# A change to a kernel

A Trainium2 kernel in raw Bass. Each change is traced through the code before it is run; then its result is given, and at the end why.

## The inputs

From the reference program:

~~~python
D_MODEL = 1024
BATCH = 1
SEQ = 512
DEPTH = 1
D_RNN = D_MODEL
N_LRU_BLOCKS = 16
LRU_BLOCK = D_RNN // N_LRU_BLOCKS
CONV_WIDTH = 4
LRU_C = 8.0
N_HEADS = 16
HEAD_DIM = 64
N_KV_GROUPS = 4
HEADS_PER_GROUP = N_HEADS // N_KV_GROUPS
D_ATTN = N_HEADS * HEAD_DIM
D_KV = N_KV_GROUPS * HEAD_DIM
CMP_LEN = 32
CMP_STRIDE = 16
CMP_HIDDEN = 256
SEL_LEN = 64
SEL_TOPK = 16
WINDOW = 512
Q_BLOCK = 64
FORCE_SCORE = 1e4
R_SEL = SEL_LEN // CMP_STRIDE
R_CMP = CMP_LEN // CMP_STRIDE
ALIBI_MAX_BIAS = 8.0
D_FF = 2816
D_PLE = 256
NORM_EPS = 1e-6
_IN_SIZES = (D_RNN, D_RNN, D_ATTN, D_KV, D_KV, D_KV, D_KV, D_KV, D_KV, 3 * N_HEADS, D_MODEL, D_MODEL)
D_IN = sum(_IN_SIZES)
IN_SPLITS = tuple(int(c) for c in np.cumsum(_IN_SIZES)[:-1])
DEPTH_2 = 2
CTX_LEN = 256
GRID_W = 64
N_HEADS_2 = 8
N_KV_HEADS = 2
GQA = N_HEADS_2 // N_KV_HEADS
ATTN_WIDTH = N_HEADS_2 * HEAD_DIM
KV_WIDTH = N_KV_HEADS * HEAD_DIM
WINDOW_2 = 128
ATTN_BLOCK = 128
ATTN_SCALE = HEAD_DIM ** -0.5
CHUNK = 128
def setup_inputs(seed=0):
    out = dict(first_inputs(seed))
    for name, value in second_inputs(seed + 1).items():
        if name != "x":
            out[name + "_2"] = value
    return out
def setup_inputs(seed=0):
    import zlib
    import numpy as np
    out = dict(_drawn_inputs(seed))
    spreads = {}
    factors = {'lru_ba': 7.438,
     'lru_bx': 5.674,
     'cmp_pos_k': 26.358,
     'cmp_pos_v': 3.229,
     'ple_b_gate': 23.205,
     'attn_sink_2': 46.497,
     'gm_bs_2': 23.555,
     'b_rg_2': 5.25,
     'b_re_2': 15.719,
     'ctx_2': 3.009}
    for name, (base, spread) in spreads.items():
        noise = np.random.default_rng([zlib.crc32(name.encode()), seed]).standard_normal(out[name].shape)
        drawn = base * np.exp(spread * noise) if base else spread * noise
        out[name] = jnp.asarray(drawn.astype(out[name].dtype))
    for name, factor in factors.items():
        out[name] = (out[name] * factor).astype(out[name].dtype)
    return out
~~~

## The kernel

This version passes the check below. Parts that the changes do not touch are left out, as marked.

~~~python
from contextlib import ExitStack, contextmanager
import itertools
import numpy as np
import concourse.bass as bass
from concourse import mybir
P = 128
F32 = mybir.dt.float32
U32 = mybir.dt.uint32
ALU = mybir.AluOpType
ACT = mybir.ActivationFunctionType
AX = mybir.AxisListType.X
D = 1024
KT = D // P
S = 512
ST = S // P
NHEAD, HD, NGRP = 16, 64, 4
# ... lines 17 to 29 left out
C = 256
T = S + C
TT = T // P
# ... lines 33 to 43 left out
        self.sem, self.base = sem, 0
    def wait(self, eng, n):
        eng.wait_ge(self.sem, n + self.base)
    def passed(self, n):
        self.base += n
class Ring:
    SLOTS, EARLY_SLOTS = 6, 4
    EARLY = 19
    WORDS = 4096
    def __init__(self, nc, ctx, chunks):
        self.buf = ctx.enter_context(nc.sbuf_tensor("weight_ring", [P, self.SLOTS, self.WORDS], F32))
        self.landed = [ctx.enter_context(nc.semaphore(f"weights_landed{s}")) for s in range(self.SLOTS)]
        self.chunks, self.loads, self.uses = chunks, 0, 0
# ... lines 57 to 68 left out
    def view(self, n, words=None):
        return self.buf[:, self.slot(n), 0:words or self.WORDS]
    def feed(self, sp, upto):
        while self.loads < min(upto, len(self.chunks)):
            n, src = self.loads, self.chunks[self.loads]
            words = int(np.prod(src.shape[1:]))
            dst = self.view(n, words)
            if len(src.shape) == 3:
                dst = dst.rearrange("p (a b) -> p a b", a=src.shape[1])
# ... lines 78 to 81 left out
    def take(self, eng, words=None, n=None):
        if n is None:
            n = self.uses
            self.uses += 1
        eng.wait_ge(self.landed[self.slot(n)], 16 * self.turn(n))
        return self.view(n, words)
    def used(self, sem, value, n=None):
        self.last_use[self.uses - 1 if n is None else n] = (sem, value)
# ... lines 90 to 94 left out
        def _(sp):
            for s in signals:
                sp.sem_inc(s.sem, 1)
# ... lines 98 to 108 left out
            def _(dve):
                c.nc.vector.memset(c.mean_w[:, :], 1.0 / D)
                if c.stat_count == 1:
                    c.nc.vector.memset(c.ones[:, :], 1.0)
                    c.nc.vector.memset(c.eps[:, :], EPS)
        yield
def project(nc, out, weights, rhs, tiles=KT):
    for k in range(tiles):
        last = nc.tensor.matmul(out, weights[:, k * P:(k + 1) * P], rhs(k), start=(k == 0), stop=(k == tiles - 1))
    return last
HALF, KH = S // 2, KT // 2
def half(h):
    return slice(h * HALF, (h + 1) * HALF)
FIRST, SIXTH, SEVENTH, FIFTH, WHOLE, FOURTH, THIRD = range(1, 8)
class Pairs:
    def __init__(self, c):
        sem = lambda n: Signal(c.sem(f"pair_{n}"))
# ... lines 126 to 149 stand in the diff
    v.tensor_tensor(f.T2, B22, f.T1, ALU.subtract)
    dve.drain()
    v.tensor_tensor(f.T4, f.T2, B21, ALU.subtract).then_inc(f.token_sums.sem, 1)
def weight_sums(c, pool, p, top, bottom):
    f, g = c.pairs, c.nc.gpsimd
    A11, A12, A21, A22 = top[:, 0:KH * P], top[:, KH * P:], bottom[:, 0:KH * P], bottom[:, KH * P:]
    if p >= 2:
        f.product.wait(pool, 7 * (p - 1))
    g.tensor_tensor(f.S1(p), A21, A22, ALU.add).then_inc(f.weight_sums.sem, 1)
    pool.drain()
    g.tensor_tensor(f.S2(p), f.S1(p), A11, ALU.subtract).then_inc(f.weight_sums.sem, 1)
    g.tensor_tensor(A21, A11, A21, ALU.subtract).then_inc(f.weight_sums.sem, 1)
    pool.drain()
# ... lines 163 to 178 stand in the diff
    if p >= 1:
        f.crossed.wait(pe, p)
# ... lines 181 to 186 stand in the diff
    product(f.bank5, f.S4(p), B22, starts=False)
def read_first(c, act, p, scale=1.0):
    f = c.pairs
    f.product.wait(act, 7 * p + FIRST)
# ... lines 191 to 215 stand in the diff
    squared, rooted, var_ready = c.ph[0], c.ph[2], c.sig("ln_var_ready")
    npiece = S // NORM_WIDTH
    cols = lambda i: slice(i * NORM_WIDTH, (i + 1) * NORM_WIDTH)
    with ExitStack() as ctx:
        SQ = ctx.enter_context(nc.sbuf_tensor("x_squared", [P, KT, S], F32))
        with nc.Block(no_gpsimd_drain=True) as block:
            @block.sync
            def _(sp):
# ... lines 224 to 226 left out
                for dst, src in c.const_loads:
                    sp.dma_start(dst, src).then_inc(c.consts_landed, 16)
# ... lines 229 to 232 left out
            def _(act):
# ... lines 234 to 237 left out
                for i in range(npiece):
                    var_ready.wait(act, i + 1)
# ... lines 240 to 242 left out
            def _(pe):
                for i in range(npiece):
                    squared.wait(pe, i + 1)
                    for k in range(KT):
                        last = nc.tensor.matmul(ps[:, i, 0:NORM_WIDTH], c.mean_w[:, :], SQ[:, k, cols(i)],
                                                start=(k == 0), stop=(k == KT - 1))
                    last.then_inc(var_ready.sem, 1)
# ... lines 250 to 262 left out
def recurrent_mixer(c):
    nc, H, Y, ps, ring = c.nc, c.H, c.Y, c.ps, c.ring
    with ExitStack() as ctx:
        def sb(name, shape):
            return ctx.enter_context(nc.sbuf_tensor(name, shape, F32))
        sem = c.sem
# ... lines 269 to 285 left out
        z_read = sem("rnn_z_read")
# ... lines 287 to 290 left out
        at = {step: p for p, step in enumerate(order)}
        after = {j: order[at["gate", j] + 1] for j in range(KT)}
# ... lines 293 to 312 left out
        with nc.Block(no_gpsimd_drain=True) as block:
            @block.gpsimd
            def _(pool):
                nc.gpsimd.memset(WG[:], 0.0).then_inc(zeroed, 1)
                for p, step in enumerate(order):
                    (n, t), (m, u) = halves(*step)
                    weight_sums(c, pool, p, wide(n)(ring.take(pool, n=n))[t], wide(m)(ring.take(pool, n=m))[u])
            @block.tensor
            def _(pe):
                for n in range(KT + 1):
                    ring.uses += 1
                def pair(step):
# ... lines 325 to 331 stand in the diff
                    if kind == "gate":
                        ring.used(f.product.sem, 7 * (at[step] + 1), n=j)
                        if j == 0:
                            pe.wait_ge(gates_w, 64)
# ... lines 336 to 341 left out
                f.whole_read.wait(pe, len(order) - 1)
# ... lines 343 to 346 left out
            def _(act):
                def copy_whole(step):
                    kind, j = step
                    f.product.wait(act, 7 * at[step] + WHOLE)
                    if kind == "conv" and j >= 2:
                        act.wait_ge(xc_ready, j - 1)
                    nc.scalar.copy(outputs(*step)[0][:, half(0)], f.bank1(at[step])).then_inc(f.whole_read.sem, 1)
# ... lines 354 to 358 left out
                nc.scalar.copy(XR[:, 0, CONV - 1:], ps[:, 7, :]).then_inc(z_read, 1)
# ... lines 360 to 388 left out
            def _(dve):
# ... lines 390 to 405 left out
                def inner(step):
                    to = outputs(*step)
# ... lines 408 to 410 left out
                def outer(step):
                    to = outputs(*step)
# ... lines 413 to 455 left out
            def _(sp):
                sp.wait_ge(zeroed, 1)
                for g, w in enumerate((c.ios["lru_wa"], c.ios["lru_wx"])):
                    for h in range(2):
                        sp.dma_start(WG[64 * h:64 * h + 64, g, :, 64 * h:64 * h + 64],
                                     w.rearrange("(t h) d e -> h d t e", h=2)[h]).then_inc(gates_w, 16)
                ring.feed(sp, ring.uses + Ring.EARLY_SLOTS)
# ... lines 463 to 468 left out
    nc, H, ps, ring, Q, KK = c.nc, c.H, c.ps, c.ring, c.Q, c.KK
    with ExitStack() as ctx:
        def sb(name, shape):
            return ctx.enter_context(nc.sbuf_tensor(name, shape, F32))
# ... lines 473 to 480 left out
        z_ready, z_read = c.att_z_ready, c.sem("att_z_read")
# ... lines 482 to 614 left out
    nc, ps, Q, H, ring = c.nc, c.ps, c.Q, c.H, c.ring
# ... lines 616 to 625 left out
            def _(sp):
                sp.dma_start(PC[:, :, :], c.ios["cmp_bias"]).then_inc(bias_in, 16)
                sp.dma_start(MASK[:, :, :], c.ios["cmp_mask"]).then_inc(mask_in, 16)
                for h in range(3):
                    sp.dma_start(c.bias[:, h, :], c.ios["causal_bias"][h]).then_inc(c.bias_in[h], 16)
# ... lines 631 to 703 left out
def done(r, tiles):
    return r == tiles
# ... lines 706 to 708 left out
    nc, ps, Q, KK = c.nc, c.ps, c.Q, c.KK
    with ExitStack() as ctx:
        def sb(name, shape):
            return ctx.enter_context(nc.sbuf_tensor(name, shape, F32))
        BIAS, bias_in, ring = c.bias, c.bias_in, c.ring
# ... lines 714 to 716 left out
        by_tile = o_read, = [c.sig("attn_o_read")]
# ... lines 718 to 732 left out
            def _(sp):
                ring.feed(sp, c.early_chunk + Ring.SLOTS)
                for h in range(3, NHEAD):
                    m_ready.wait(sp, ((h - 3) // 2 * UNITS + UNITS - 1) * 4 + (2 if (h - 3) % 2 == 0 else 4))
                    sp.dma_start(BIAS[:, h % 3, :], c.ios["causal_bias"][h]).then_inc(bias_in[h % 3], 16)
# ... lines 738 to 861 left out
        last = c.nc.tensor.matmul(out, c.mean_w[:, :], squares[:, k], start=(k == 0), stop=(k == KT - 1))
# ... lines 863 to 868 left out
        last = v.scalar_tensor_tensor(out=out[:, k], in0=src[:, k, half(h)], scalar=c.vec(gain, k),
                                      in1=c.rstd[:, half(h)], op0=ALU.mult, op1=ALU.mult)
# ... lines 871 to 876 left out
    nc, ps, ring, H, X, Y, Q = c.nc, c.ps, c.ring, c.H, c.X, c.Y, c.Q
# ... lines 878 to 881 left out
        z_ready, z_read, y_ready = (c.sig(f"project_{n}").sem for n in ("z_ready", "z_read", "added"))
        squared, rooted, finished, var_ready = c.ph[0], c.ph[2], c.ph[3], c.sig("ln_var_ready")
# ... lines 884 to 983 left out
            def _(sp):
                ring.feed(sp, ring.uses + Ring.SLOTS)
# ... lines 986 to 999 left out
    nc, ps, ring, H = c.nc, c.ps, c.ring, c.H
# ... lines 1001 to 1004 left out
        U3 = ctx.enter_context(nc.sbuf_tensor("ffn_sum3", [P, HALF], F32))
        z_ready, silu_ready, a_ready = c.sem("ffn_z_ready"), c.sem("ffn_silu_ready"), c.sem("ffn_hidden_ready")
        o_ready = c.sem("ffn_out_ready")
        cond_in, cond_silu, ada_used = c.sem("conditions_landed"), c.sem("conditions_silu"), c.sem("ada_chunks_used")
        token_sums, weight_sums, first_copied = c.pairs.token_sums, c.pairs.weight_sums, c.pairs.first_read
        diagonal, crossed = c.pairs.diagonal, c.pairs.crossed
        token_sums.passed(1)
        zeros_in = c.x_in
        squared, rooted, finished, var_ready = c.ph[0], c.ph[2], c.ph[3], c.sig("ln_var_ready")
# ... lines 1014 to 1018 left out
        at = {which: ring.uses + n for n, which in enumerate(order)}
        PLAIN = 2
        B11, B12, B21, B22 = H[:, 0:KH, half(0)], H[:, 0:KH, half(1)], H[:, KH:KT, half(0)], H[:, KH:KT, half(1)]
        scratch = out.rearrange("p k t -> p (k t)")
        T1, T2, T4 = (scratch[:, n * KH * HALF:(n + 1) * KH * HALF].rearrange("p (k t) -> p k t", k=KH) for n in range(3))
        T3 = B12
        tail = scratch[:, 3 * KH * HALF:]
        U2 = lambda p: tail[:, (p % 2) * HALF:(p % 2 + 1) * HALF]
        UP = tail[:, 2 * HALF:4 * HALF]
        slot = lambda n: c.X[:, 2 * n:2 * n + 2, S:T]
        S1, S2, S4 = (lambda p: slot(2 * p % 3)), (lambda p: slot(3)), (lambda p: slot((2 * p + 1) % 3))
        in_slot = lambda s: lambda k: s[:, k // 2, (k % 2) * P:(k % 2 + 1) * P]
        in_chunk = lambda w: lambda k: w[:, k * P:(k + 1) * P]
        COPIED, SIX, WHOLE, SEVEN, FIVE, FOUR, LAST = range(1, 8)
# ... lines 1033 to 1266 left out
def per_layer_embedding(c):
    nc, ps, ring, X = c.nc, c.ps, c.ring, c.X
    with ExitStack() as ctx:
        PT_ = ctx.enter_context(nc.sbuf_tensor("ple_p", [P, 2, S], F32))
        SG = ctx.enter_context(nc.sbuf_tensor("ple_gate", [P, KT, S], F32))
        p_in, z_ready, s_ready, t_ready, added = (c.spare.pop() for _ in range(5))
# ... lines 1273 to 1292 left out
            def _(act):
                for j in range(KT):
                    z_ready.wait(act, j + 1)
                    nc.scalar.activation(SG[:, j, :], ps[:, j % 4, :], ACT.Sigmoid, bias=c.vec("ple_b", j))\
                        .then_inc(s_ready.sem, 1)
# ... lines 1298 to 1307 left out
            def _(sp):
                sp.dma_start(PT_[:, :, :], c.ios["pT"].rearrange("(k p) t -> p k t", p=P)).then_inc(p_in.sem, 16)
                sp.dma_start(X[:, :, S:T], c.ios["ctxT"].rearrange("(k p) t -> p k t", p=P)).then_inc(c.x_in, 16)
                ring.feed(sp, ring.uses + Ring.SLOTS)
                sp.wait_ge(c.x_in, 32)
# ... lines 1313 to 1316 left out
NPIECE = 384
H2_ORDER = [h for t in range(4) for h in (t, 4 + t)]
U_AT = {0: 1, S: S + 2}
UW = T + 3
# ... lines 1321 to 1327 left out
        self.tiles = self.cols // P
# ... lines 1329 to 1336 left out
SLOTS = max(u.most * u.cap for u in UNITS)
# ... lines 1338 to 1345 left out
NK = KAT["half"].stop
# ... lines 1347 to 1350 left out
    for a, b, i, at, mask in ((0, 1, 1, 128, 0), (1, 0, 1, 128, 0), (0, 1, 2, 256, 384), (1, 0, 2, 256, 384)))
def window_steps(with_context):
# ... lines 1353 to 1355 left out
    for k, (segs, prods) in enumerate(WIN_STEPS):
        a, at = segs[0][0], 768 if k < 2 else 0
        i = ST + k // 2
        out.append((segs[:1] + [(a, i, at, 256, 384)] + segs[1:], prods + [(a, i, at, S, C)]))
    return out
def second_chunks(ios):
    out = []
    for l in range(NL):
# ... lines 1364 to 1370 stand in the diff
    return out
def expert_chunks(ios, l, e):
    at = slice(l * NEXP + e, l * NEXP + e + 1) if isinstance(e, int) else bass.ds(e + l * NEXP, 1)
    up = [ios[n][at].rearrange("e (h p c) n -> p (e h) (c n)", h=2, c=4) for n in ("w1", "w3")]
    return up + [ios["w2"][at].rearrange("e (g p c) n -> p (e g) (c n)", g=2, c=2)]
def second_setup(c):
    c.signals = {}
    c.spare = []
# ... lines 1379 to 1390 left out
        def _(dve):
            for k in range(KT):
                for v, (at, width) in enumerate(parts):
                    nc.vector.tensor_scalar(HX[:, k, at:at + width], c.X[:, k, at:at + width],
                                            c.mod[:, l, 8 * (n + 1) + k, v:v + 1], c.mod[:, l, 8 * n + k, v:v + 1],
                                            ALU.mult, ALU.add)
def mixer_inputs(c, l, HX, MIX, K, VG, parts):
    nc, ps, ring = c.nc, c.ps, c.ring
    last_layer = l == NL - 1
    whole = [(0, S)] if last_layer else [(0, NPIECE), (NPIECE, NPIECE)]
    ntok = (S if last_layer else T) // P
    with ExitStack() as ctx:
        def sb(name, shape):
            return ctx.enter_context(nc.sbuf_tensor(f"{name}_{l}", shape, F32))
        UP, CX = sb("conv_in", [P, 2, UW]), sb("conv_cx", [P, 2, T])
        COS, SIN, ROT = sb("rope_cos", [P, S]), sb("rope_sin", [P, S]), sb("rope_rot", [P, P])
        WS, BS, CW = sb("gm_w", [P, 4, P]), sb("gm_b", [P, 2, P]), sb("conv2_w", [P, 2, 3])
        BN, MV, RV = sb("gm_bn", [P, TT, 6]), sb("gm_mean_var", [P, TT, 2]), sb("gm_rstd", [P, TT, 2])
        consts, z_ready, z_read = c.sig("stage_transfers_landed"), c.sig("mix2_z_ready"), c.sig("mix2_z_read")
        nat_ready, nat_read = c.sig("mix2_nat_ready"), c.sig("mix2_nat_read")
# ... lines 1411 to 1438 stand in the diff
                    n = NPIECE if i < ntok else P
                    for k in range(KT):
# ... lines 1441 to 1482 stand in the diff
                    sp.dma_start(dst, c.ios[src]).then_inc(consts.sem, 16)
                sp.dma_start(WS[:, :, :], c.ios["gm_w"][l]).then_inc(consts.sem, 16)
                sp.dma_start(BS[:, :, :], c.ios["gm_b"][l]).then_inc(consts.sem, 16)
                sp.dma_start(CW[:, :, :], c.ios["conv2"][l]).then_inc(consts.sem, 16)
                ring.feed(sp, ring.uses + Ring.SLOTS)
            @block.scalar
            def _(act):
                for i in range(TT):
                    nat_ready.wait(act, i + 1)
                    last = nc.scalar.copy(VG[:, i, 0:P], ps[:, 4 + i % 2, 0:P])
# ... lines 1493 to 1515 stand in the diff
                nat_read.wait(dve, TT)
                for i in range(ntok):
                    v.bn_stats(BN[:, i, :], VG[:, i, P:])
                dve.drain()
                for i in range(ntok):
                    v.bn_aggr(MV[:, i, :], BN[:, i, :])
                dve.drain()
# ... lines 1523 to 1583 stand in the diff
    width = T if l < NL - 1 else S
    with ExitStack() as ctx:
        def sb(name, shape):
            return ctx.enter_context(nc.sbuf_tensor(f"{name}_{l}", shape, F32))
        MASK, SINK, LEAST = sb("win_mask", [P, 1024]), sb("win_sink", [P, H2]), sb("win_minus_sink", [P, H2])
        PR, PT = sb("win_probs", [P, 2, 1408]), sb("win_turned", [P, 2, 1408])
        NM, RS, ES, SC = (sb(f"win_{n}", [P, 2, 4]) for n in ("negmax", "sum", "sink_exp", "scale"))
        SUNK = sb("win_step_sinks", [P, 4, len(plan), len(plan[0][0])])
        consts, sunk = c.sig("win_consts_landed"), c.sig("attn_pool_done")
# ... lines 1593 to 1612 left out
        with nc.Block(no_gpsimd_drain=True) as block:
            @block.sync
            def _(sp):
                sp.dma_start(MASK[:, :], c.ios["win_mask"]).then_inc(consts.sem, 16)
                sp.dma_start(SINK[:, :], c.ios["sink"][l]).then_inc(consts.sem, 16)
# ... lines 1618 to 1731 left out
    nc, ps, ring = c.nc, c.ps, c.ring
    with ExitStack() as ctx:
        Z = ctx.enter_context(nc.sbuf_tensor(f"mix2_out_{l}", [P, 4, S], F32))
        z_ready, z_read, added = c.sig("project_z_ready"), c.sig("project_z_read"), c.sig("project_added")
        pieces = [(k, v, at, n) for k in range(KT) for v, (at, n) in enumerate(parts)]
# ... lines 1737 to 1762 left out
            def _(dve):
                for u, (tile, v, at, n) in enumerate(pieces):
                    z_read.wait(dve, u + 1)
                    x = c.X[:, tile, at:at + n]
                    nc.vector.scalar_tensor_tensor(out=x, in0=x, scalar=ALPHA, in1=Z[:, u % 4, 0:n],
                                                   op0=ALU.mult, op1=ALU.add).then_inc(added.sem, 1)
            @block.sync
            def _(sp):
                ring.feed(sp, ring.uses + Ring.SLOTS)
# ... lines 1772 to 1774 left out
    nc, ps, X = c.nc, c.ps, c.X
# ... lines 1776 to 1779 left out
    squared, var_ready = c.sig("ln_squared"), c.sig("ln_var_ready")
# ... lines 1781 to 1789 left out
        def sb(name, shape):
            c.stat_count = c.stat_count + 1
            return ctx.enter_context(nc.sbuf_tensor(f"{name}{c.stat_count}", shape, F32))
        VAR = sb("ln_var", [P, 2, T])
        HX, l, which = modulated
# ... lines 1795 to 1797 left out
        scale_of = lambda k, i: c.mod[:, l, 8 * (which + 1) + k, group(i):group(i) + 1]
# ... lines 1799 to 1906 left out
        def sb(name, shape):
            return ctx.enter_context(c.nc.sbuf_tensor(f"{name}_{l}", shape, F32))
# ... lines 1909 to 1913 left out
        self.consts = c.sig("route_consts_landed")
# ... lines 1915 to 1917 left out
        for dst, src in ((self.WR[:, :, :], ios["w_router"][self.l].rearrange("(k p) n -> p k n", p=P)),
                         (self.BR[:, :], ios["b_router"][self.l]), (self.TRI[:, :], ios["earlier"]),
                         (self.K32[:, :], ios["router_consts"][self.l]), (self.IDS[:, :], ios["token_ids"][self.l])):
            sp.dma_start(dst, src).then_inc(self.consts.sem, 16)
def route(c, l, router, R, nt):
    nc, ps, units_of = c.nc, c.ps, UNITS[l]
    cap, nblk, steps = units_of.cap, units_of.most, units_of.steps
    with ExitStack() as ctx:
        def sb(name, shape, dt=F32):
            return ctx.enter_context(nc.sbuf_tensor(f"{name}_{l}", shape, dt))
# ... lines 1928 to 1949 left out
            def _(sp):
                for b in range(3):
                    router.stored[b].wait(sp, 16 * len(range(b, nt, 3)))
# ... lines 1953 to 1987 left out
            def _(act):
                to_exp.wait(act, 1)
                nc.scalar.activation(GE[:, 0:nt, :], GE[:, 0:nt, :], ACT.Exp)
                nc.scalar.activation(V1[:, 3, 0, 0:nt], V1[:, 2, 0, 0:nt], ACT.Exp).then_inc(exped.sem, 1)
# ... lines 1992 to 2080 left out
                v.scalar_tensor_tensor(out=single, in0=units, scalar=1.0, in1=const("inner"), op0=ALU.is_le, op1=ALU.mult)
# ... lines 2082 to 2086 left out
                v.tensor_tensor(several, const("inner"), single, ALU.subtract)
# ... lines 2088 to 2185 left out
                v.tensor_scalar(R.index[:, 0:nblk], ps[:, 5, 0:nblk], const("half"), None, ALU.add).then_inc(placed.sem, 1)
# ... lines 2187 to 2210 left out
        def sb(name, shape, dt, ctx=ctx):
            return ctx.enter_context(c.nc.sbuf_tensor(f"{name}_{l}", shape, dt))
        self.slot, self.gate = sb("slots", [P, 2, TT], U32), sb("expert_gates", [P, 2, TT], F32)
# ... lines 2214 to 2219 left out
    nc, ps, ring = c.nc, c.ps, c.ring
    units = UNITS[l]
    cap, groups, cols, tiles = units.cap, units.groups, units.cols, units.tiles
    quarters, hidden_rows = groups == 4, slice(0, 2 * units.cap)
    with ExitStack() as ctx:
        def sb(name, shape, dt=F32):
            return ctx.enter_context(nc.sbuf_tensor(f"{name}_{l}", shape, dt))
# ... lines 2227 to 2424 left out
                def place(parts):
                    at = slice(parts[0] * Ring.WORDS // 4, (parts[-1] + 1) * Ring.WORDS // 4)
                    last = v.tensor_copy(THIRD[:, 0, at], THIRD[:, 3, at])
                    if parts[-1] == 3:
                        last.then_inc(third_copied.sem, 1)
# ... lines 2430 to 2491 left out
    nc, ps, X = c.nc, c.ps, c.X
# ... lines 2493 to 2498 left out
    turned, added = c.sig("combine_turned"), c.sig("combine_added")
    mean_ready, centred = c.sig("ln_mean_ready"), c.sig("ln_centred")
    squared, var_ready = c.sig("ln_squared"), c.sig("ln_var_ready")
    rooted, scaled, shifted = c.ph[1], c.ph[2], c.ph[3]
    with ExitStack() as ctx:
        def sb(name, shape):
            c.stat_count = c.stat_count + 1
            return ctx.enter_context(nc.sbuf_tensor(f"{name}{c.stat_count}", shape, F32))
# ... lines 2507 to 2514 left out
        scale_of = lambda k, i: c.mod[:, to, 8 * (which + 1) + k, group(i):group(i) + 1]
# ... lines 2516 to 2651 left out
        def _(dve):
            nc.vector.memset(c.mean_w[:, :], 1.0 / D)
    def sb(name, shape, l, stack):
        return stack.enter_context(nc.sbuf_tensor(f"{name}_{l}", shape, F32))
    def mixer_buffers(l):
        outer, inner = ExitStack(), ExitStack()
# ... lines 2658 to 2662 left out
        parts = both if l < NL - 1 else seq
# ... lines 2664 to 2694 left out
def second_arrays(np_, a, arrays, tiles):
# ... lines 2696 to 2717 left out
    consts = np_.zeros((NL, P, NK), np_.float32)
# ... lines 2719 to 2754 left out
    def tiles(name, at, n):
        return ios[name][at:at + n].rearrange("t p w -> p t w")
# ... lines 2757 to 2768 left out
def build_program(nc, ios):
    with ExitStack() as ctx:
        c = Core()
        c.nc, c.ios = nc, ios
        def sb(name, shape, dt=F32):
            return ctx.enter_context(nc.sbuf_tensor(name, shape, dt))
        def sem(name):
            return ctx.enter_context(nc.semaphore(name))
        c.sem = sem
        c.sb = sb
        c.ring = Ring(nc, ctx, chunk_list(ios))
        c.ps = ctx.enter_context(nc.psum_tensor("psum", [P, 8, 512], F32))
# ... lines 2781 to 2786 left out
        c.att_z_ready, c.gm_ready = sem("att_z_ready"), sem("attn_gates_projected")
        c.w2_landed, c.out_read, c.x_in = sem("cmp_w2_landed"), sem("ffn_out_read"), sem("context_landed")
        c.ph = [Signal(sem(f"{name}")) for name in
                ("stage_squares_or_tiles", "stage_partial_sums", "stage_means", "stage_inverse")]
        c.const_loads = [(c.ident[:, :], ios["ident"]), (c.vecs[:, :, :], ios["vecs"])]
# ... lines 2792 to 2797 stand in the diff
            c.H = fsb("normed", [P, KT, S])
            with ExitStack() as mixers:
                c.Y = fsb("mixed", [P, KT, S], mixers)
                with stat_buffers(c):
# ... lines 2802 to 2826 left out
    def tiles(w):
        k, f = w.shape
        return _np.ascontiguousarray(w.reshape(k // P, P, f // P, P).transpose(2, 1, 0, 3)).reshape(f // P, P, k)
# ... lines 2830 to 2893 left out
~~~

## The check

Each version is built for the chip and then run in the instruction-level simulator with its race detector on. The run must end, and the outputs must be finite and agree with the reference within bounds. A version can fail by a data race, a semaphore race, a deadlock, NaN or inf, wrong values, a read of memory that it has not written, or a refusal by the build. The simulator fills memory that was never written with NaN and refuses most reads of bytes that still belong to an earlier tile. The race detector takes semaphore waits and drains, with what follows from them, as order. Queue order serves between TensorE's matmuls and transposes, except in the row-tile case below; on another engine it does not order a compute instruction's write after an earlier compute instruction's read, whatever the distance. It also counts as data races, when nothing orders them, two engines on one PSUM bank and 32-partition quadrant, reads included; two matmuls from different row tiles of one tiling mode into one bank and quadrant; and two Pool instructions in which different Q7 cores both read or both write the same 16 partitions, the cores being counted from each operand's start partition. A wait on an engine's compute instruction covers its earlier compute instructions. Most reads of SBUF or PSUM bytes last written under another tensor's name are refused, padding included.

## Change 1, to the kernel above

~~~diff
--- before.py
+++ after.py
@@ -126,24 +126,32 @@
         self.product, self.token_sums, self.weight_sums = sem("products"), sem("token_sums"), sem("weight_sums")
         self.first_read, self.whole_read = sem("first_read"), sem("whole_read")
         self.diagonal, self.crossed = sem("diagonal"), sem("crossed")
-        spare, ps = c.ring.buf[:, Ring.EARLY_SLOTS:, :], c.ps
-        sums = spare[:, 1, :].rearrange("p (n k t) -> p n k t", n=4, k=KH)
-        self.T1, self.T2, self.T3, self.T4 = (sums[:, n] for n in range(4))
-        piece = lambda at, n: spare[:, 0, at:at + n]
-        self.S1, self.S2, self.S4 = (lambda p, n=n: piece((3 * (p % 2) + n) * KH * P, KH * P) for n in range(3))
-        self.U2 = lambda p: piece(6 * KH * P + (p % 2) * HALF, HALF)
-        self.U3 = piece(6 * KH * P + 2 * HALF, HALF)
-        self.bank6, self.bank7, self.bank5, self.bank4 = (ps[:, n, 0:HALF] for n in range(4))
-        self.bank1 = lambda p: ps[:, 4 + p % 2, 0:HALF]
+    def place(self, c, width, first_banks, banks, sums, weights, outer, inner):
+        self.width, self.depth = width, len(first_banks)
+        self.tight = banks[0] == banks[3]
+        self.bank1 = lambda p: c.ps[:, first_banks[p % len(first_banks)], 0:width]
+        self.bank6, self.bank7, self.bank5, self.bank4 = (c.ps[:, n, 0:width] for n in banks)
+        self.T1, self.T2, self.T3, self.T4 = sums
+        self.S1, self.S2, self.S4 = (lambda p, n=n: weights[(3 * p + n) % len(weights)] for n in range(3))
+        self.U2, self.U3 = (lambda p: outer[p % 2]), inner
+    def half(self, h):
+        return slice(h * self.width, (h + 1) * self.width)
+    def quarters(self, x):
+        h0, h1 = self.half(0), self.half(1)
+        return x[:, 0:KH, h0], x[:, 0:KH, h1], x[:, KH:KT, h0], x[:, KH:KT, h1]
     def passed(self, n):
         for x, each in ((self.product, 7), (self.weight_sums, 4), (self.first_read, 1), (self.whole_read, 1),
                         (self.diagonal, 1), (self.crossed, 1)):
             x.passed(each * n)
-def quarters(x):
-    return x[:, 0:KH, half(0)], x[:, 0:KH, half(1)], x[:, KH:KT, half(0)], x[:, KH:KT, half(1)]
+def early_pairs(c):
+    spare, each = c.ring.buf[:, Ring.EARLY_SLOTS:, :], KH * P
+    sums = spare[:, 1, :].rearrange("p (n k t) -> p n k t", n=4, k=KH)
+    piece = lambda at, n: spare[:, 0, at:at + n]
+    c.pairs.place(c, HALF, (4, 5), (0, 1, 2, 3), [sums[:, n] for n in range(4)], [piece(n * each, each) for n in range(6)],
+                  [piece(6 * each + n * HALF, HALF) for n in range(2)], piece(6 * each + 2 * HALF, HALF))
 def token_sums(c, dve, x):
     f, v = c.pairs, c.nc.vector
-    B11, B12, B21, B22 = quarters(x)
+    B11, B12, B21, B22 = f.quarters(x)
     v.tensor_tensor(f.T1, B12, B11, ALU.subtract)
     v.tensor_tensor(f.T3, B22, B12, ALU.subtract)
     dve.drain()
@@ -163,16 +171,20 @@
     g.tensor_tensor(f.S4(p), A12, f.S2(p), ALU.subtract).then_inc(f.weight_sums.sem, 1)
 def pair_products(c, pe, p, top, bottom, x):
     f = c.pairs
-    B11, B12, B21, B22 = quarters(x)
+    B11, B12, B21, B22 = f.quarters(x)
     def product(to, weights, rhs, starts=True, stops=True):
         for k in range(KH):
             last = c.nc.tensor.matmul(to, weights[:, k * P:(k + 1) * P], rhs[:, k], start=(starts and k == 0),
                                       stop=(stops and k == KH - 1), skip_group_check=not (starts and stops))
         last.then_inc(f.product.sem, 1)
-    if p >= 2:
-        f.whole_read.wait(pe, p - 1)
+    if p >= f.depth:
+        f.whole_read.wait(pe, p - f.depth + 1)
     product(f.bank1(p), top[:, 0:KH * P], B11, stops=False)
+    if p == 0:
+        f.token_sums.wait(pe, 1)
     f.weight_sums.wait(pe, 4 * p + 2)
+    if p >= 1 and f.tight:
+        f.crossed.wait(pe, p)
     product(f.bank6, f.S2(p), f.T2)
     f.weight_sums.wait(pe, 4 * p + 3)
     product(f.bank7, bottom[:, 0:KH * P], f.T3)
@@ -181,6 +193,8 @@
     product(f.bank5, f.S1(p), f.T1, stops=False)
     f.first_read.wait(pe, p + 1)
     product(f.bank1(p), top[:, KH * P:], B21, starts=False)
+    if f.tight:
+        f.diagonal.wait(pe, p + 1)
     product(f.bank4, bottom[:, KH * P:], f.T4)
     f.diagonal.wait(pe, p + 1)
     f.weight_sums.wait(pe, 4 * p + 4)
@@ -191,25 +205,28 @@
     if p >= 2:
         f.crossed.wait(act, p - 1)
     c.nc.scalar.mul(f.U2(p), f.bank1(p), scale).then_inc(f.first_read.sem, 1)
+def sum_to(c, to, bank, scale, added):
+    for dst, a, b in (to if isinstance(to, list) else [(to, 0, c.pairs.width)]):
+        last = c.nc.vector.scalar_tensor_tensor(out=dst, in0=bank[:, a:b], scalar=scale, in1=added[:, a:b],
+                                                op0=ALU.mult, op1=ALU.add)
+    return last
 def inner_sums(c, dve, p, to22, scale=1.0):
-    f, v = c.pairs, c.nc.vector
+    f = c.pairs
     f.first_read.wait(dve, p + 1)
     f.product.wait(dve, 7 * p + SIXTH)
-    v.scalar_tensor_tensor(out=f.U2(p), in0=f.bank6, scalar=scale, in1=f.U2(p), op0=ALU.mult, op1=ALU.add)
+    sum_to(c, f.U2(p), f.bank6, scale, f.U2(p))
     dve.drain()
     f.product.wait(dve, 7 * p + SEVENTH)
-    v.scalar_tensor_tensor(out=f.U3, in0=f.bank7, scalar=scale, in1=f.U2(p), op0=ALU.mult, op1=ALU.add)
+    sum_to(c, f.U3, f.bank7, scale, f.U2(p))
     dve.drain()
     f.product.wait(dve, 7 * p + FIFTH)
-    v.scalar_tensor_tensor(out=to22, in0=f.bank5, scalar=scale, in1=f.U3, op0=ALU.mult, op1=ALU.add)\
-        .then_inc(f.diagonal.sem, 1)
+    sum_to(c, to22, f.bank5, scale, f.U3).then_inc(f.diagonal.sem, 1)
 def outer_sums(c, dve, p, to21, to12, scale=1.0):
-    f, v = c.pairs, c.nc.vector
+    f = c.pairs
     f.product.wait(dve, 7 * p + FOURTH)
-    v.scalar_tensor_tensor(out=to21, in0=f.bank4, scalar=-scale, in1=f.U3, op0=ALU.mult, op1=ALU.add)
+    sum_to(c, to21, f.bank4, -scale, f.U3)
     f.product.wait(dve, 7 * p + THIRD)
-    v.scalar_tensor_tensor(out=to12, in0=f.bank5, scalar=scale, in1=f.U2(p), op0=ALU.mult, op1=ALU.add)\
-        .then_inc(f.crossed.sem, 1)
+    sum_to(c, to12, f.bank5, scale, f.U2(p)).then_inc(f.crossed.sem, 1)
 NORM_WIDTH = 256
 def norm_and_start(c, ios):
     nc, ps, X, H = c.nc, c.ps, c.X, c.H
@@ -325,7 +342,6 @@
                     (n, t), (m, u) = halves(*step)
                     pair_products(c, pe, at[step], wide(n)(ring.take(pe, n=n))[t], wide(m)(ring.take(pe, n=m))[u], H)
                 project(nc, ps[:, 7, :], wide(0)(ring.take(pe, n=0))[0], lambda k: H[:, k, :]).then_inc(c.att_z_ready, 1)
-                f.token_sums.wait(pe, 1)
                 for step in order:
                     kind, j = step
                     pair(step)
@@ -1364,7 +1380,7 @@
         def tiles(name, at, n, per):
             return ios[name][per * l + at:per * l + at + n].rearrange("t p w -> p t w")
         out += [ios["w_nat2"][l].rearrange("(k p) n -> p k n", p=P)]
-        out += [tiles("w_in2", 0, 4, 13), tiles("w_in2", 4, 4, 13), tiles("w_in2", 8, 4, 13), tiles("w_in2", 12, 1, 13)]
+        out += [tiles("w_in2", 12, 1, 13), tiles("w_in2", 8, 4, 13), tiles("w_in2", 0, 4, 13), tiles("w_in2", 4, 4, 13)]
         out += [tiles("w_out2", 0, 4, KT), tiles("w_out2", 4, 4, KT)]
         for e in FIXED:
             out += expert_chunks(ios, l, e)
@@ -1411,28 +1427,52 @@
         rot_ready, rot_read = c.sig("mix2_rot_ready"), c.sig("mix2_rot_read")
         var_ready, root_ready = c.sig("mix2_var_ready"), c.sig("mix2_root_ready")
         v_ready, gm_ready = c.sig("mix2_v_ready"), c.sig("mix2_gm_ready")
-        def place(tile, at, n):
+        width = (S if last_layer else T) // 2
+        keys = whole + [(S, C)] if last_layer else whole
+        PAIRS = (8, 10, 0, 2, 4, 6)
+        f, each, nrot = c.pairs, KH * width, 5
+        at_nat, at_keys, at_in = ring.uses, ring.uses + 1, ring.uses + 2
+        slots, cursor = (ring.view(at_nat), ring.view(at_keys)), [0, 0]
+        def piece(r, n):
+            cursor[r] += n
+            assert cursor[r] <= Ring.WORDS
+            return slots[r][:, cursor[r] - n:cursor[r]]
+        by_tile = lambda x: x.rearrange("p (k t) -> p k t", k=KH)
+        T1, T2, T4 = (by_tile(piece(r, each)) for r in (0, 0, 1))
+        formed = [piece(0 if cursor[0] + KH * P <= Ring.WORDS else 1, KH * P) for n in range(6)]
+        inner = piece(1, width)
+        if last_layer:
+            outer = [piece(1, width) for n in range(2)]
+        else:
+            own = sb("pair_sums", [P, 2, width])
+            outer = [own[:, n, :] for n in range(2)]
+        f.place(c, width, (0,), (1, 2, 3, 1), (T1, T2, HX[:, 0:KH, width:2 * width], T4), formed, outer, inner)
+        in_pair = lambda w, tile: (w[:, tile % 4], w[:, tile % 4 + 1])
+        four = lambda w: w.rearrange("p (s w) -> p s w", s=4)
+        def row(tile, h):
+            at = h * width
             if tile < 2:
                 out = []
                 for start, end in ((0, S), (S, T)):
-                    a, b = max(at, start), min(at + n, end)
+                    a, b = max(at, start), min(at + width, end)
                     if a < b:
                         out.append((UP[:, tile, U_AT[start] + a - start:U_AT[start] + b - start], a - at, b - at))
                 return out
-            if tile < 4:
-                return [(CX[:, tile - 2, at:at + n], 0, n)]
-            if tile < 12:
-                return [(MIX[:, tile if tile < 8 else tile - 8, at:at + n], 0, n)]
-            return [(K[:, at:at + n], 0, n)]
-        pieces = [(tile, at, n) for tile in range(13)
-                  for at, n in (whole + [(S, C)] if tile == 12 and last_layer else whole)]
-        nrot = 5
-        upto = lambda tile: sum(1 for p in pieces if p[0] < tile)
-        NBANK = 3
+            if tile in (2, 3, 6, 7):
+                return [(CX[:, tile % 2, at:at + width], 0, width)]
+            return [(MIX[:, tile if tile < 8 else tile - 8, at:at + width], 0, width)]
+        scale_of = lambda tile: HD ** -0.5 if tile >= 8 else 1.0
         with nc.Block(no_gpsimd_drain=True) as block:
+            @block.gpsimd
+            def _(pool):
+                nat_read.wait(pool, TT)
+                z_read.wait(pool, len(keys))
+                for p, tile in enumerate(PAIRS):
+                    weight_sums(c, pool, p, *in_pair(four(ring.take(pool, n=at_in + p // 2)), tile))
             @block.tensor
             def _(pe):
-                w = ring.take(pe, KT * NPIECE).rearrange("p (k n) -> p k n", k=KT)
+                ring.uses += 5
+                w = ring.take(pe, KT * NPIECE, n=at_nat).rearrange("p (k n) -> p k n", k=KT)
                 for i in range(TT):
                     if i >= 2:
                         nat_read.wait(pe, i - 1)
@@ -1441,42 +1481,41 @@
                         last = nc.tensor.matmul(ps[:, 4 + i % 2, 0:n], HX[:, k, i * P:(i + 1) * P], w[:, k, 0:n],
                                                 start=(k == 0), stop=(k == KT - 1))
                     last.then_inc(nat_ready.sem, 1)
-                ring.used(nat_ready.sem, nat_ready.base + TT)
-                def rotate(j):
-                    z_read.wait(pe, upto(9 + j))
-                    if j >= 2:
-                        rot_read.wait(pe, j - 1)
+                w = ring.take(pe, KT * P, n=at_keys)
+                for u, (at, n) in enumerate(keys):
+                    project(nc, ps[:, u, 0:n], w, lambda k: HX[:, k, at:at + n]).then_inc(z_ready.sem, 1)
+                v_ready.wait(pe, 1)
+                nat_read.wait(pe, TT)
+                consts.wait(pe, 16 * 6)
+                for h in range(2):
+                    for i in range(ntok):
+                        for g in (2 * h, 2 * h + 1):
+                            bank, to = (4 + h, i * P) if i < ST else (6, h * C + (i - ST) * P)
+                            last = nc.tensor.matmul(ps[64 * (g % 2):64 * (g % 2) + 64, bank, to:to + P],
+                                                    VG[:, i, P + g * 64:P + (g + 1) * 64], WS[:, g, :],
+                                                    start=True, stop=True)
+                last.then_inc(gm_ready.sem, 1)
+                def rotate(m, j):
+                    if j < 4:
+                        f.whole_read.wait(pe, j // 2 + 1)
+                        f.crossed.wait(pe, j // 2 + 1)
+                    else:
+                        v_ready.wait(pe, 2)
+                    if m >= 2:
+                        rot_read.wait(pe, m - 1)
                     src = MIX[:, j, 0:S] if j < 4 else K[:, 0:S]
-                    nc.tensor.matmul(ps[:, 6 + j % 2, :], ROT[:, :], src, start=True, stop=True)\
+                    nc.tensor.matmul(ps[:, 6 + m % 2, :], ROT[:, :], src, start=True, stop=True)\
                         .then_inc(rot_ready.sem, 1)
-                chunk_of = None
-                for u, (tile, at, n) in enumerate(pieces):
-                    if tile // 4 != chunk_of:
-                        if chunk_of is not None:
-                            ring.used(z_ready.sem, z_ready.base + u)
-                        chunk_of = tile // 4
-                        w = ring.take(pe, KT * P * (4 if tile < 12 else 1)).rearrange("p (s w) -> p s w", w=KT * P)
-                    if tile >= 10 and at == 0:
-                        rotate(tile - 10)
-                    if tile == 8 and at == 0:
-                        v_ready.wait(pe, 1)
-                        nat_read.wait(pe, TT)
-                        consts.wait(pe, 16 * 6)
-                        for h in range(2):
-                            for i in range(ntok):
-                                for g in (2 * h, 2 * h + 1):
-                                    bank, to = (4 + h, i * P) if i < ST else (3, h * C + (i - ST) * P)
-                                    last = nc.tensor.matmul(ps[64 * (g % 2):64 * (g % 2) + 64, bank, to:to + P],
-                                                            VG[:, i, P + g * 64:P + (g + 1) * 64], WS[:, g, :],
-                                                            start=True, stop=True)
-                        last.then_inc(gm_ready.sem, 1)
-                    if u >= NBANK:
-                        z_read.wait(pe, u - NBANK + 1)
-                    project(nc, ps[:, u % NBANK, 0:n], w[:, tile % 4], lambda k: HX[:, k, at:at + n])\
-                        .then_inc(z_ready.sem, 1)
-                ring.used(z_ready.sem, z_ready.base + len(pieces))
-                for j in (3, 4):
-                    rotate(j)
+                z_read.wait(pe, len(keys))
+                for p, tile in enumerate(PAIRS):
+                    pair_products(c, pe, p, *in_pair(four(ring.take(pe, n=at_in + p // 2)), tile), HX)
+                    for m, j in (((0, 4),), ((1, 0), (2, 1)), ((3, 2), (4, 3)), (), (), ())[p]:
+                        rotate(m, j)
+                done = lambda n: (f.product.sem, f.product.base + 7 * n)
+                for i in range(3):
+                    ring.used(*done(2 * i + 2), n=at_in + i)
+                ring.used(*done(len(PAIRS)), n=at_nat)
+                ring.used(f.crossed.sem, f.crossed.base + len(PAIRS), n=at_keys)
             @block.sync
             def _(sp):
                 for dst, src in ((COS[:, :], "rope_cos"), (SIN[:, :], "rope_sin"), (ROT[:, :], "rope_rot")):
@@ -1493,23 +1532,30 @@
                     if i < ntok:
                         last = nc.scalar.activation(VG[:, i, P:], ps[:, 4 + i % 2, P:NPIECE], ACT.Gelu_apprx_tanh)
                     last.then_inc(nat_read.sem, 1)
-                for u, (tile, at, n) in enumerate(pieces):
-                    if u == upto(3):
-                        var_ready.wait(act, 1)
-                        nc.scalar.activation(RV[:, 0:ntok, 1], RV[:, 0:ntok, 0], ACT.Sqrt).then_inc(root_ready.sem, 1)
+                var_ready.wait(act, 1)
+                nc.scalar.activation(RV[:, 0:ntok, 1], RV[:, 0:ntok, 0], ACT.Sqrt).then_inc(root_ready.sem, 1)
+                for u, (at, n) in enumerate(keys):
                     z_ready.wait(act, u + 1)
-                    for dst, a, b in place(tile, at, n):
-                        src = ps[:, u % NBANK, a:b]
-                        if 8 <= tile < 12:
-                            last = nc.scalar.mul(dst, src, HD ** -0.5)
-                        elif tile in (6, 7):
-                            last = nc.scalar.activation(dst, src, ACT.Gelu_apprx_tanh)
-                        else:
-                            last = nc.scalar.copy(dst, src)
-                    last.then_inc(z_read.sem, 1)
+                    nc.scalar.copy(K[:, at:at + n], ps[:, u, 0:n]).then_inc(z_read.sem, 1)
+                for p, tile in enumerate(PAIRS):
+                    read_first(c, act, p, scale_of(tile))
+                    f.product.wait(act, 7 * p + WHOLE)
+                    if tile in (2, 6):
+                        f.diagonal.wait(act, p + 1)
+                    (dst, _, _), = row(tile, 0)
+                    if tile == 6:
+                        last = nc.scalar.activation(dst, f.bank1(p), ACT.Gelu_apprx_tanh)
+                    else:
+                        last = nc.scalar.mul(dst, f.bank1(p), scale_of(tile))
+                    last.then_inc(f.whole_read.sem, 1)
+                f.crossed.wait(act, len(PAIRS))
+                nc.scalar.activation(CX[:, 0, width:2 * width], CX[:, 0, width:2 * width], ACT.Gelu_apprx_tanh)
+                nc.scalar.activation(CX[:, 1, 0:2 * width], CX[:, 1, 0:2 * width], ACT.Gelu_apprx_tanh)\
+                    .then_inc(z_read.sem, 1)
             @block.vector
             def _(dve):
                 v = nc.vector
+                B11, B12, B21, B22 = f.quarters(HX)
                 consts.wait(dve, 16 * 6)
                 for at in (0, S + 1, UW - 1):
                     v.memset(UP[:, :, at:at + 1], 0.0)
@@ -1523,61 +1569,93 @@
                 v.tensor_scalar(MV[:, 0:ntok, 1], MV[:, 0:ntok, 1], EPS, None, ALU.add)
                 dve.drain()
                 v.reciprocal(RV[:, 0:ntok, 0], MV[:, 0:ntok, 1]).then_inc(var_ready.sem, 1)
+                v.tensor_tensor(f.T1, B12, B11, ALU.subtract)
                 root_ready.wait(dve, 1)
                 for i in range(ntok):
                     last = v.tensor_scalar(VG[:, i, P:], VG[:, i, P:], MV[:, i, 0:1], RV[:, i, 1:2],
                                            ALU.subtract, ALU.mult)
                 last.then_inc(v_ready.sem, 1)
-                z_read.wait(dve, upto(6))
-                for start, width in parts:
-                    up = UP[:, :, U_AT[start]:U_AT[start] + width]
-                    v.tensor_tensor(up, up, CX[:, :, start:start + width], ALU.mult)
-                dve.drain()
+                dve.drain()
+                v.tensor_tensor(f.T2, B22, f.T1, ALU.subtract)
+                z_read.wait(dve, len(keys))
+                v.tensor_tensor(f.T3, B22, B12, ALU.subtract)
+                dve.drain()
+                v.tensor_tensor(f.T4, f.T2, B21, ALU.subtract).then_inc(f.token_sums.sem, 1)
+                gm_ready.wait(dve, 1)
                 for h in range(2):
-                    for start, width in parts:
-                        at, acc = U_AT[start], CX[:, h, start:start + width]
-                        v.tensor_scalar(acc, UP[:, h, at - 1:at - 1 + width], CW[:, h, 0:1], None, ALU.mult)
+                    for start, n in parts:
+                        if start < ntok * P:
+                            s = MIX[:, 6 + h, start:start + n].rearrange("p (i t) -> p i t", t=P)
+                            src = ps[:, 4 + h, :] if start == 0 else ps[:, 6, h * C:(h + 1) * C]
+                            last = v.tensor_tensor(s, src.rearrange("p (i t) -> p i t", t=P),
+                                                   BS[:, h, :].unsqueeze(1).broadcast_to([P, n // P, P]), ALU.add)
+                last.then_inc(v_ready.sem, 1)
+                def inner_of(p):
+                    inner_sums(c, dve, p, row(PAIRS[p] + 1, 1), scale_of(PAIRS[p]))
+                def outer_of(p):
+                    outer_sums(c, dve, p, row(PAIRS[p] + 1, 0), row(PAIRS[p], 1), scale_of(PAIRS[p]))
+                def rotated(m, j):
+                    x = MIX[:, j, 0:S] if j < 4 else K[:, 0:S]
+                    rot_ready.wait(dve, m + 1)
+                    v.tensor_tensor(x, x, COS[:, :], ALU.mult)
+                    v.tensor_tensor(CX[:, m % 2, 0:S], ps[:, 6 + m % 2, :], SIN[:, :], ALU.mult)\
+                        .then_inc(rot_read.sem, 1)
+                    dve.drain()
+                    v.tensor_tensor(x, x, CX[:, m % 2, 0:S], ALU.add)
+                def short_conv(h):
+                    for start, n in parts:
+                        at, acc = U_AT[start], CX[:, h, start:start + n]
+                        v.tensor_scalar(acc, UP[:, h, at - 1:at - 1 + n], CW[:, h, 0:1], None, ALU.mult)
                         for t in (1, 2):
                             dve.drain()
-                            v.scalar_tensor_tensor(out=acc, in0=UP[:, h, at - 1 + t:at - 1 + t + width],
+                            v.scalar_tensor_tensor(out=acc, in0=UP[:, h, at - 1 + t:at - 1 + t + n],
                                                    scalar=CW[:, h, t:t + 1], in1=acc, op0=ALU.mult, op1=ALU.add)
-                        dve.drain()
-                        y = MIX[:, 4 + h, start:start + width]
-                        v.tensor_tensor(y, y, acc, ALU.mult)
-                dve.drain()
-                z_read.wait(dve, upto(8))
-                gm_ready.wait(dve, 1)
-                for h in range(2):
-                    for n, (start, width) in enumerate(parts):
-                        if start < ntok * P:
-                            chunks = width // P
-                            s = CX[:, h, start:start + width].rearrange("p (i t) -> p i t", t=P)
-                            src = ps[:, 4 + h, :] if start == 0 else ps[:, 3, h * C:(h + 1) * C]
-                            v.tensor_tensor(s, src.rearrange("p (i t) -> p i t", t=P),
-                                            BS[:, h, :].unsqueeze(1).broadcast_to([P, chunks, P]), ALU.add)
-                dve.drain()
-                for h in range(2):
-                    for start, width in parts:
-                        y = MIX[:, 6 + h, start:start + width]
-                        v.tensor_tensor(y, y, CX[:, h, start:start + width], ALU.mult)
-                dve.drain()
-                for j in range(nrot):
-                    x = MIX[:, j, 0:S] if j < 4 else K[:, 0:S]
-                    rot_ready.wait(dve, j + 1)
-                    v.tensor_tensor(x, x, COS[:, :], ALU.mult)
-                    v.tensor_tensor(CX[:, j % 2, 0:S], ps[:, 6 + j % 2, :], SIN[:, :], ALU.mult)\
-                        .then_inc(rot_read.sem, 1)
-                    dve.drain()
-                    v.tensor_tensor(x, x, CX[:, j % 2, 0:S], ALU.add)
+                def times(tile):
+                    for h in range(2):
+                        for start, n in parts:
+                            y = MIX[:, tile + h, start:start + n]
+                            v.tensor_tensor(y, y, CX[:, h, start:start + n], ALU.mult)
+                inner_of(0)
+                outer_of(0)
+                rotated(0, 4)
+                inner_of(1)
+                outer_of(1)
+                inner_of(2)
+                rotated(1, 0)
+                rotated(2, 1)
+                outer_of(2)
+                rotated(3, 2)
+                rotated(4, 3)
+                inner_of(3)
+                outer_of(3)
+                dve.drain()
+                f.whole_read.wait(dve, 4)
+                for start, n in parts:
+                    up = UP[:, :, U_AT[start]:U_AT[start] + n]
+                    v.tensor_tensor(up, up, CX[:, :, start:start + n], ALU.mult)
+                dve.drain()
+                short_conv(0)
+                inner_of(4)
+                short_conv(1)
+                outer_of(4)
+                dve.drain()
+                f.whole_read.wait(dve, 5)
+                times(4)
+                inner_of(5)
+                outer_of(5)
+                z_read.wait(dve, len(keys) + 1)
+                times(6)
         consts.passed(16 * 6)
-        z_ready.passed(len(pieces))
-        z_read.passed(len(pieces))
+        z_ready.passed(len(keys))
+        z_read.passed(len(keys) + 1)
         nat_ready.passed(TT)
         nat_read.passed(TT)
         rot_ready.passed(nrot)
         rot_read.passed(nrot)
-        for s in (var_ready, root_ready, v_ready, gm_ready):
+        for s in (var_ready, root_ready, gm_ready, f.token_sums):
             s.passed(1)
+        v_ready.passed(2)
+        f.passed(len(PAIRS))
 def window_attention(c, l, MIX, K, VG):
     nc, ps = c.nc, c.ps
     plan = window_steps(l < NL - 1)
@@ -2792,6 +2870,7 @@
         c.mod = sb("modulations", [P, NL, 48, 2])
         second_setup(c)
         c.pairs = Pairs(c)
+        early_pairs(c)
         with ExitStack() as first:
             def fsb(name, shape, stack=first):
                 return stack.enter_context(nc.sbuf_tensor(name, shape, F32))
~~~

### Trace

1. The diff, hunk by hunk.
 - `Pairs`: buffers move to `place(...)`; new `width`, `depth`, `tight`; `early_pairs` gives the first mixer its old buffers.
 - `pair_products`: bank1 wait by `depth`; `token_sums` wait moved in for p == 0; `crossed` and `diagonal` waits if `tight`.
 - `sum_to`, `inner_sums`, `outer_sums`: an output may be a list of segments.
 - `recurrent_mixer`: its own `token_sums` wait removed.
 - `second_chunks`: order becomes nat, keys (tile 12), 8-11, 0-3, 4-7.
 - `mixer_inputs`: rewritten for Pool, PE, ACT and DVE, with T, S and U buffers in ring slots; signal bookkeeping changed.
 - `build_program`: calls `early_pairs(c)`.

2. First mixer. `depth` is 2, so `p >= 2` waits for `p - 1`, the old value. `weights[(3*p+n) % 6]` equals `3*(p%2)+n`. Pieces run to 6·512+3·256 = 3840 words, within 4096. Banks (0,1,2,3) give `tight` False. The first bank1 product reads H before the `token_sums` wait; `project` on the same queue already reads H. Nothing changes here.

3. Sizes for layer 0: width = 768/2 = 384, each = 4·384 = 1536. T1, T2 take slot 0 to 3072; T4 takes slot 1 to 1536. `formed`: 3072+512 = 3584, then 4096, so two in slot 0; four in slot 1: 1536+2048 = 3584. `inner`: 3968. `outer` is the separate `pair_sums` of 3 KiB per partition. Last layer: width 256, each 1024; T1, T2 to 2048; four formed to 4096; slot 1: 1024+1024+256+512 = 2816. T3 is `HX[:, 0:KH, width:2*width]`, that is B12 itself, in both.

4. Does slot 1 still hold keys weights when T4 or formed pieces are written? Keys occupy 1024 words. Pool waits `z_read >= len(keys)`, ACT's copies of the keys matmuls, and `nat_read >= TT`. DVE writes T4 after `z_read`. DVE writes T1 and T2 in slot 0: `nat_read.wait(dve, TT)` precedes. Both order after PE's reads. The refill is held by `ring.used`: at_nat by the last product, and at_keys by `crossed` 6.

5. Does at_nat's release cover the DVE's accesses in slot 0? T1, T2 are written before products that waited on `token_sums`. Pool's formed pieces there are covered by weight_sums waits. Pool reads of S1, S2 by later sums precede S4, whose increment PE waits on. The slot-1 pieces U3 (and U2 in the last layer) end with `crossed` 6; ACT's U2 write precedes, through `first_read`. PE's own reads of T4 and the formed pieces in slot 1 end by THIRD of p = 5, which `outer_sums` waits on.

6. Are six ring slots enough? Chunks at_nat through at_in+2 are five, distinct slots. `ring.uses += 5` then explicit `n`; `used` sets last_use for all five. Pool calls `ring.take(pool, n=...)` earlier than PE in build order, with explicit n, so counts hold. The sync block is traced after PE, so `ring.feed(sp, ring.uses + 6)` sees uses after +5, as before.

7. Does overwriting B12 by T3 hurt? Uses of the original B12: T1 = B12-B11 and T3; nat and keys matmuls. `z_read.wait(dve, len(keys))` precedes `T3`; nat_read TT precedes too. B12 as a product operand: the Winograd form uses B11, T2, T3, T1, B21, T4, B22. B12 is not used plain, and the products' rhs are B11, T2, T3, T1, B21, T4, B22 only. T3 in place reads B12 as in1 and writes the same elements. T1's earlier read of B12 is followed by `dve.drain()`. Is HX needed afterward? The old sixth reader was only this stage; what follows HX in its callers lies in left-out lines, though the stage is named as forming inputs MIX, K, VG.

8. T2 and T1 order: T1, then VG scaling, `dve.drain()`, T2 reads T1. T4 after drain. token_sums base: `passed(1)` per use, and the feed-forward passes 1 too. In the old code the first mixer used 1 and the ffn line `token_sums.passed(1)` passes it before the ffn. Whether the ffn's own count passes is left out; ffn's `weight_sums`, `diagonal` and `crossed` names are shared, so bases after it depend on left-out lines. Is it plausible that they passed? In the old code nothing after the ffn used them, so passing was not required. The question is whether lines 1033 to 1266 hold the passes.

9. `token_sums.passed(1)` at the ffn head suggests `recurrent_mixer` leaves token_sums unpassed, and `Pairs.passed` covers the six others but not token_sums, so it is called at some pair user's end. The ffn aliases `first_copied = c.pairs.first_read` while using `z_ready` and others as plain semaphores. If the ffn increments these and nothing passes them, PE's `f.weight_sums.wait(pe, 4p+2)` would be met early. The diff has no hunk in 1033-1266 and no change to that bookkeeping; the deciding lines are left out.

10. PSUM banks. bank1 = 0, bank6 = 1, bank7 = 2, bank5 = 3, bank4 = 1. Keys use banks 0 and 1; PE waits `z_read` len(keys) before pairs. nat uses 4, 5; gm uses 4, 5, 6; rotations 6, 7. Gate-matmuls in bank 6 (layer 0) are read by DVE before `v_ready` 2; rotate(0, 4) waits that. Bank 4/5 writes wait `nat_read` TT. Rotation m = 2 on bank 6 waits rot_read 1; m = 3 waits 2; m = 4 waits 3.

11. Bank reuse inside a pair: bank4 (bank 1) after bank6's read: `diagonal` p+1 is incremented after the bank6 read. Next pair's bank6 waits `crossed` p, after the bank4 read. bank7 next pair follows `crossed` too. bank5 of the next pair follows. bank1 at p waits `whole_read` p. But is bank1's ACT read_first versus PE's accumulation ordered? `first_read` p+1 precedes. Within bank5, S4·B22 continues after DVE's FIFTH read, by `diagonal`.

12. Deadlock test on pair p: ACT read_first needs FIRST; for p >= 2 `crossed` p-1. ACT whole copy for tile 2 and 6 waits `diagonal` p+1, reached with products through FIFTH. The product order is FIRST, SIXTH, SEVENTH, FIFTH, WHOLE, FOURTH, THIRD; diagonal needs none of ACT's whole copy. Rotations on PE after p = 1: `rotate(1,0)` waits whole_read 1, crossed 1, rot_read needs m >= 2. `rotate(2,1)` waits rot_read 1: DVE `rotated(0,4)` comes after outer_of(0), before inner_of(1). `rotate(0,4)` follows pair 0 on PE and needs v_ready 2. After pair 2 PE does rotate(3,2): needs crossed 2, rot_read 2, done in `rotated(1,0)` before outer_of(2). rotate(4,3) needs rot_read 3, from rotated(2,1). These close.

13. The pair-2 order: DVE does inner_of(2), rotated(1,0), rotated(2,1), outer_of(2); PE issued rotations 1, 2 before pair 2. Rotation scratch CX[:, 0/1, 0:S] versus CX as tile 2/3 output at p = 3: ACT writes `row(2,0)` = CX[:, 0, 0:384] in pair 3 after `diagonal` 4, which inner_of(3) increments after rotated(4,3). For p = 5, ACT writes CX[:,0] after `diagonal` 6, after `short_conv` and `times(4)`. So tile 2 and 6 waits fit. Is `rotated` x's first write ordered? MIX[:, 0] for j = 0 was written by ACT (half 0) and DVE (half 1); DVE's wait rot_ready covers PE's whole_read wait. For the second half, DVE wrote MIX[:, j] with crossed, PE waited.

14. Rotated's `x*COS` in place, PE's read of x ended by rot_ready. Successive `rotated` write CX[:, m%2] for m = 2 after m = 0's read: rotated(0) reads CX[:,0] last; before m = 2 come drains in inner_of(1). For m = 3 writing CX[:,1], m = 1's read precedes the drain in rotated(2); m = 4 writing CX[:,0]: m = 2's read precedes rotated(3)'s drain.

15. U2 and U3 hazards on DVE. U3 written by inner_of(p+1), read by outer_of(p)'s first op: the first drain in inner_of(p+1) lies between. U2(p) read at outer, ACT overwrite at p+2 waits crossed p+1. inner_of's U2 in place, then drained. The last `sum_to` of inner reads U3 after drain.

16. Segment lists. `row(1,1)` for layer 0: at = 384..768 gives two segments: (UP[1, 385:513], 0, 128) and (UP[1, 514:770], 128, 384), right. `row(0,0)`: one segment of width 384, so the ACT unpack holds; last layer width 256: 0..256, one. The tile pairs (8,9), (10,11), (0,1)... with rows 8-11 to MIX 0-3. 2-3 to CX; 6-7 to CX, 4-5 to MIX 4-5. Chunk at_in+p//2: p 0,1 → 8-11; p 2,3 → 0-3; p 4,5 → 4-7. tile%4 fits.

17. Multiplicand order: UP (0,1) * CX (2,3), conv, times(4): MIX 4,5 times conv; MIX 6,7 hold gm sums, times gelu CX. ACT's UP writes at p = 2 and DVE's multiply: `f.whole_read.wait(dve, 4)` covers both. UP's zeroed columns were written by DVE. times(4): reads CX[h] and MIX halves from ACT, waited by whole_read 5. short_conv(1)'s last write and short_conv(0) are followed by drains; `outer_of(4)` then drain.
   For p = 5 DVE writes CX[:, 1, ...] in inner_of(5) right after times(4) reads CX[:, 1]. Is there a drain? inner_sums drains twice before `to22`, so yes. ACT's final gelu on CX waits crossed 6. Half 0 of tile 6 was gelu'd at copy, then only [width:2width] of h = 0 and all of h = 1.

18. ACT reads its own U2 or bank? Final gelu range CX[:,1] was written by DVE, ordered. Last layer uses 512 of CX; parts presumably seq. Final `times(6)` waits z_read len(keys)+1. Early SINK: old layers' `place` for ACT scale: copies scaled by HD**-0.5, inner_sums' U2 scaled by read_first; U2 then adds scaled banks. Consistent.

19. Pool legality: TENSOR_TENSOR on SBUF only. In `weight_sums`, p >= 2 waits product 7(p-1), so pieces cycle of 6 suit. Pool writes A21 in place in the ring chunk, as PE reads `bottom[:, 0:KH*P]`. Chunk words untouched otherwise. Pool S1(p) in slots 0/1 at p = 0 versus DVE T1 writes are disjoint.

20. Read of bytes under another tensor's name: ring stays "weight_ring"; slot bytes are written before read. `own` adds 3 KiB in layer 0; space total cannot be formed.

21. PE fp32 matmul N of 384 fits a bank. The gm matmuls in layer 0: for `i >= ST` bank 6, columns h*256 to h*256 + 256. v_ready 1 waited. In old code ordering between row groups used the same VG operands at K = 128, so row tile is one. Column groups differ by quadrant.

22. Weighing. Everything traced closes; among what remains open are the bases left by the ffn and numerical error from Winograd sums, where cancellation in fp32 is slight, though routing decisions may shift. The riskiest new access is T3 over B12 in HX, closed by `z_read.wait(dve, len(keys))` with `nat_read.wait(dve, TT)`. The forecast is a pass.

Verdict before the run: it passes the check (chance of passing: 72 in 100).

### Result

The version passed the check. It also gave the right result on a Trainium2 chip.

## Why change 1 passed

A near version deadlocked:

~~~text
DeadlockException: Deadlock detected!
simulate(): machine quiescent with 25 timeline(s) still parked — deadlock:
  Core 0: PE waits for DVE, DVE waits for PE.
  The program has branches, so an instruction said to be still to come may never run.
  Core 0: PE is stuck at I-7649 (Matmult, kernel.py:177): pair_diagonal (Sem123) is 42 and must be >= 43. DVE I-7937 (TensorScalarPtr, kernel.py:210) would add 1, but comes 13 instructions after I-7920, where DVE is stuck; 8 more instructions would add to it.
  Core 0: DVE is stuck at I-7920 (TensorTenso
~~~

From that version to this one:

~~~diff
--- before.py
+++ after.py
@@ -1510,11 +1510,11 @@
                 for p, tile in enumerate(PAIRS):
                     pair_products(c, pe, p, *in_pair(four(ring.take(pe, n=at_in + p // 2)), tile), HX)
-                    for m, j in ((), ((0, 4),), ((1, 0), (2, 1)), ((3, 2), (4, 3)), (), ())[p]:
+                    for m, j in (((0, 4),), ((1, 0), (2, 1)), ((3, 2), (4, 3)), (), (), ())[p]:
                         rotate(m, j)
                 done = lambda n: (f.product.sem, f.product.base + 7 * n)
                 for i in range(3):
                     ring.used(*done(2 * i + 2), n=at_in + i)
-                for n in (at_nat, at_keys):
-                    ring.used(*done(len(PAIRS)), n=n)
+                ring.used(*done(len(PAIRS)), n=at_nat)
+                ring.used(f.crossed.sem, f.crossed.base + len(PAIRS), n=at_keys)
             @block.sync
             def _(sp):
@@ -1618,7 +1618,7 @@
                 inner_of(0)
                 outer_of(0)
+                rotated(0, 4)
                 inner_of(1)
                 outer_of(1)
-                rotated(0, 4)
                 inner_of(2)
                 rotated(1, 0)
~~~

The easiest place to break is the interleaving of PE's `rotate` calls with the Vector engine's `rotated` calls. The Vector order is `outer_of(2)`, `rotated(3, 2)`, `rotated(4, 3)`, `inner_of(3)`. `rotated(3, 2)` waits for `rot_ready` 4, and only `inner_of(3)` raises `diagonal` to 4.

The near version's tuple placed `(3, 2), (4, 3)` at p = 3, so PE issued them after pair 3. Pair 3 itself stops at `f.diagonal.wait(pe, p + 1)`. The message shows this: PE needs `pair_diagonal` 43 and has 42, which is likely a base of 39 plus 3. The increment it needs, I-7937, comes after I-7920, where DVE is stuck. I-7920 is likely the first multiply of `rotated(3, 2)`. One increment plus 8 more makes 9, which is three pairs left in this layer and six in the next.

The tuple `(((0, 4),), ((1, 0), (2, 1)), ((3, 2), (4, 3)), (), (), ())` issues them after pair 2. Their waits are `whole_read` 2, `crossed` 2 and `rot_read` 2 and 3, all met before `outer_of(2)`. Pair 3 then waits for `crossed` 3, which `outer_of(2)` gives before `rotated(3, 2)`. The rule is queue order: a matmul or a Vector instruction that waits holds back the ones queued behind it on its engine.

The same hunk releases `at_keys` on `f.crossed`, which covers the last read of `U3` there; a refill race under the earlier release was not run.

The trace in hindsight. Steps 12 and 13 decided it: rotations 1 and 2 are issued before pair 2, and `rotate(3,2)` and `rotate(4,3)` after pair 2. Step 12 closes the PE waits with correct values. It does not set the Vector engine's wait for `rot_ready` 4 against `diagonal` 4, the cycle the near version met; step 13 only records that `inner_of(3)` follows `rotated(4,3)`. Step 22 names T3 over B12 as the riskiest access, and its closing waits are right.

Steps 8 and 9 rested on left-out lines about the semaphore bases after the feed-forward, and step 7 on left-out uses of HX. The pass settles these for the simulator, and the right result on the chip agrees.

To carry over. When matmuls are moved between paired products on one engine, check that each is issued before any product whose wait depends on a Vector instruction queued behind the reader of that matmul.
